# A change to a kernel

A Trainium2 kernel in Tile. Each change is traced through the code before it is run; then its result is given, and at the end why.

## The inputs

From the reference program:

~~~python
D_MODEL = 1024
BATCH = 1
SEQ = 4096
DEPTH = 1
CTX_LEN = 256
GRID_W = 64
D_HYENA = D_MODEL // 2
D_RNN = D_MODEL // 2
D_MIX = D_HYENA + D_RNN
RNN_HEADS = 8
RNN_BLOCK = D_RNN // RNN_HEADS
D_IN = 4 * D_HYENA + 2 * D_RNN
HYENA_SHORT = 3
RNN_CONV = 4
FILTER_EMB = 33
FILTER_BANDS = (FILTER_EMB - 1) // 2
FILTER_HIDDEN = 64
FILTER_TARGET = 1e-2
FAST_DECAY = 0.3
SLOW_DECAY = 1.5
RG_C = 8.0
EPS = 1e-6
kernel_name = "hyena_rglru_hybrid_dit_block"
~~~

The reference program's inputs, by name, type and shape:

~~~text
x: float32 [1, 4096, 1024]
c: float32 [1, 1024]
ctx: float32 [1, 256, 1024]
c_ctx: float32 [1024]
w_mod: float32 [1, 1024, 3072]
b_mod: float32 [1, 3072]
norm_g: float32 [1, 1024]
w_in: float32 [1, 1024, 3072]
hy_conv_w: float32 [1, 3, 1536]
hy_conv_b: float32 [1, 1536]
f_w1: float32 [1, 33, 64]
f_b1: float32 [1, 64]
f_w2: float32 [1, 64, 64]
f_b2: float32 [1, 64]
f_w3: float32 [1, 64, 64]
f_b3: float32 [1, 64]
f_w4: float32 [1, 64, 1024]
f_freq: float32 [1, 3, 64]
hy_bias: float32 [1, 512]
rg_conv_w: float32 [1, 4, 512]
rg_conv_b: float32 [1, 512]
rg_wa: float32 [1, 2, 8, 64, 64]
rg_ba: float32 [1, 2, 512]
rg_wx: float32 [1, 2, 8, 64, 64]
rg_bx: float32 [1, 2, 512]
rg_lam: float32 [1, 2, 512]
br_norm_h: float32 [1, 512]
br_norm_r: float32 [1, 512]
w_out: float32 [1, 1024, 1024]
final_g: float32 [1024]
~~~

## The kernel

This version passes the check below. Parts that the changes do not touch are left out, as marked.

~~~python
import itertools
import math
from contextlib import ExitStack
import numpy as np
import concourse.bass as bass
import concourse.tile as tile
from concourse import mybir
F32 = mybir.dt.float32
F16 = mybir.dt.float16
I32 = mybir.dt.int32
BF16 = mybir.dt.bfloat16
AF = mybir.ActivationFunctionType
OP = mybir.AluOpType
PSUM = bass.MemoryType.PSUM
DRAM = bass.MemoryType.DRAM
AX = mybir.AxisListType
T = 4096
TC = 256
D = 1024
NB = 4
WB = 12
FFT = 1.75
INV = 1.65
LAG = 3
DC = (1, 2, 2, 2.5, 2.5, 3, 3, 3.5, 3.5, 4, 5, 5)
CT = 5
ML = 1
MK = 1
FS = 10
RQ = 1
OD = 7
OP1 = (0, 0)
RL = 8
IZ = 3
OP2 = 1
OP3 = 2
PW = ()
IA = (1, 1)
FL = (2, 3)
SIDE = 64
FG = 2
OX = (0, 4, 0, 0, 0, 0, 2, 0)
ET = mybir.EngineType
MS = ()
XS = ((1, 2), (1, 2))
PB = {"mm": 3, "fa": 2, "fb": 2, "sm": 1}
FD = 4.95
XK = ((6, 9), (1, 6))
NX = 11
D0 = (8, 11, 11.5, 12, 12.5, 13, 13, 14, 16, 17, 17)
WO = (9, 13, 16)
SEQ = [(2, "zr"), (2, "x0"), (1, "x0"), (1, "zr"), (0, "x0"), (0, "zh"), (0, "zr"), (2, "zh"), (1, "zh")]
XL = [(6, "zr"), (5, "zr"), (4, "zr"), (3, "zr"), (2, "zr"), (1, "x0"), (0, "x0"), (2, "zh")]
DS = (1, 3, 3.5, 4.5, 5.5, 7, 7, 9, 9, 10)
DA = ((11, 12, 12.5, 13, 13.5, 14, 15, 15), (1, 2, 2.5, 3, 3.5, 4, 5, 6), (0, 2, 2.5, 3.5, 4.5, 6, 7, 9))
EPS = 1e-6
MAGIC = 1.5 * 2.0 ** 23
INV2PI = 1.0 / (2.0 * math.pi)
C1 = 6.28125
C2 = 2.0 * math.pi - 6.28125
PI_IN = 3.1415925
COLS = {"x0": 0, "x1": 4, "v": 8, "zh": 12, "xr": 16, "zr": 20}
def split16(a):
    hi = a.astype(np.float16)
    lo = (a - hi.astype(np.float64)).astype(np.float16)
    return hi, lo
def tables():
    f32 = np.float32
    t = {}
    quarter = D // 4
    omega = (1.0 / (f32(10000.0) ** (np.arange(quarter, dtype=f32) / f32(quarter)))).astype(f32)
    ang = (np.arange(64, dtype=f32)[:, None] * omega[None, :]).astype(f32)
    t["t_pos"] = np.concatenate([np.sin(ang), np.cos(ang)], axis=1).astype(f32)
    pos = np.arange(T, dtype=f32)
    tt = np.linspace(0.0, 1.0, T, dtype=f32)
    w = (f32(2.0 * math.pi) * pos / f32(T)).astype(f32)
    f = np.linspace(1e-4, 15, 16, dtype=f32)
    fw = (f[None, :] * w[:, None]).astype(f32)
    z = np.concatenate([tt[:, None], np.cos(fw), -np.sin(fw)], axis=1).astype(f32)
    n2 = np.arange(64)[:, None]
    j = np.arange(64)[None, :]
    pf = (64 * j + n2).reshape(-1)
    pb = (T - 64 * j - n2).reshape(-1)
    t["t_z"] = np.ascontiguousarray(np.concatenate([z[pf[:2048]], z[pf[2048:]]], axis=1).T)
    dec = np.zeros((128, 64), f32)
    dec[:64] = -tt[pf].reshape(64, 64).T
    db = np.where(pb == T, f32(-1e4), -tt[np.minimum(pb, T - 1)]).astype(f32)
    dec[64:] = db.reshape(64, 64).T
    t["t_dec"] = dec
    delta = np.abs(np.linspace(math.log(1e-2) / 1.5, math.log(1e-2) / 0.3, 512, dtype=f32))
# ... lines 91 to 142 left out
    return t
def bcast(ap, n=128):
    return bass.AP(tensor=ap.tensor, offset=ap.offset, ap=[[0, n]] + [list(p) for p in ap.ap])
class K:
    def __init__(self, tc, a, out, dbg=None):
        self.tc, self.nc, self.a, self.out, self.dbg = tc, tc.nc, a, out, dbg or {}
    def mm(self, out, lhsT, rhs, start, stop):
        self.nc.tensor.matmul(out, lhsT, rhs, start=start, stop=stop)
    def mms(self, out, lhsT, rhs, start, stop):
        with self.tc.high_priority(offset=-SIDE):
            self.mm(out, lhsT, rhs, start, stop)
    def pow2(self, pool, sumsq, m, q, tag, bufs=3):
        nc = self.nc
        h = pool.tile([128, 1], I32, name="p2h_" + tag, bufs=bufs)
        nc.vector.tensor_scalar(h, sumsq.bitcast(I32), 24, None, op0=OP.logical_shift_right)
        s = pool.tile([128, 1], I32, name="p2s_" + tag, bufs=bufs)
        nc.vector.tensor_scalar(s, h, -8388608.0, (m + 189) * 8388608.0, op0=OP.mult, op1=OP.add)
        r = pool.tile([128, 1], I32, name="p2r_" + tag, bufs=bufs)
        nc.vector.tensor_scalar(r, h, 8388608.0, (65 - m + q) * 8388608.0, op0=OP.mult, op1=OP.add)
        return s.bitcast(F32), r.bitcast(F32)
    def total(self, pool, psum, part, tag, bufs=2):
        pb = pool.tile([128, 1], BF16, name="p2b_" + tag, bufs=bufs)
        self.nc.vector.tensor_copy(pb, part)
        ps = psum.tile([128, 512], F32, name="sm", tag="sm", bufs=PB["sm"])
        self.mms(ps[:, :1], self.onesb, pb, True, True)
        t = pool.tile([128, 1], F32, name="p2t_" + tag, bufs=bufs)
        self.nc.vector.tensor_copy(t, ps[:, :1])
        return t
    def build(self):
        tc = self.tc
        with ExitStack() as es:
            self.dram = es.enter_context(tc.tile_pool(name="dram", bufs=1, space=DRAM))
            self.cp = es.enter_context(tc.tile_pool(name="cp", bufs=1))
            self.ps = es.enter_context(tc.tile_pool(name="ps", bufs=1, space=PSUM))
            dr = lambda n, s, d=F32: self.dram.tile(s, d, name=n)
            self.s1D = dr("s1D", [2, D])
            self.gD = dr("gD", [1, D])
            self.XD = [dr(f"XD{i}", [128, 2, 8, 512], F16) for i in range(6)]
            self.uD = [dr(f"uD{b}", [128, T]) for b in range(NB)]
            self.VuD = dr("VuD", [128, NB, 64, 256], F16)
# ... lines 183 to 191 left out
            self.wp = es.enter_context(tc.tile_pool(name="wp", bufs=1))
            self.xp_ = es.enter_context(tc.tile_pool(name="xq", bufs=1))
# ... lines 194 to 201 left out
    def pst(self, tag, bufs, shape=(128, 512)):
        return self.ps.tile(list(shape), F32, name=tag, tag=tag, bufs=PB[tag])
    def pull(self, gen, n=100000):
        for _ in range(n):
            if next(gen, "end") == "end":
                return
    def consts(self):
        nc, a, cp = self.nc, self.a, self.cp
        self.ident = cp.tile([128, 128], F32, name="ident")
        nc.scalar.dma_start(self.ident, a["t_id"])
        self.ones = cp.tile([128, 128], F32, name="ones")
        nc.vector.memset(self.ones, 1.0)
        self.onesb = cp.tile([128, 128], BF16, name="onesb")
        nc.vector.memset(self.onesb, 1.0)
        self.col = cp.tile([128, 110], F32, name="col")
        self.sT = cp.tile([128, 2, 8], F32, name="sT")
        self.usq = cp.tile([128, NB, 8], F32, name="usq")
        self.shl = cp.tile([128, 2, 8, 2], F16, name="shl")
        self.smax = cp.tile([128, 2], F32, name="smax")
        self.kp = cp.tile([128, 8], F32, name="kp")
        self.km = cp.tile([128, 8], F32, name="km")
        self.cs = cp.tile([128, NB], F32, name="cs")
        self.rrr = cp.tile([128, 32], F32, name="rrr")
        self.su = [None] * NB
    def ccol(self, i):
        return self.col[:, i:i + 1]
    def columns(self, pool):
        nc, a = self.nc, self.a
        rows = pool.tile([126, 128], F32, name="rows")
        nc.sync.dma_start(rows, a["rows"])
        ps = self.pst("sm", 1)
        nc.tensor.transpose(ps[:, :126], rows, self.ident[:126, :126])
        nc.scalar.activation(self.sT, ps[:, :16].rearrange("p (s k) -> p s k", s=2), AF.Silu)
        nc.vector.tensor_copy(self.col, ps[:, 16:126])
    def tap_sums(self):
        v, c = self.nc.vector, self.col
        self.sums = []
        for n, b, first in ((3, 12, 0), (4, NB, 48)):
            t = self.cp.tile([128, n + 1, b], F32, name=f"sums{n}")
# ... lines 241 to 245 left out
            if n == 4:
                v.tensor_add(t[:, n], t[:, n], tap(2))
            self.sums.append(t)
    def tap_scales(self, pool, name, j, es, be):
        nc = self.nc
        r = name == "xr"
        n, b, first = (4, NB, 48) if r else (3, 12, 0)
        k = j if r else COLS[name] + j
        bias = self.ccol((64 if r else 36) + k)
        sw = pool.tile([128, 4], F32, name="sw", bufs=WB + 4)
        nc.vector.tensor_scalar(sw[:, :n], self.col[:, first:first + b * n].rearrange("p (q b) -> p b q", b=b)[:, k, :],
                                es, None, op0=OP.mult)
        g = pool.tile([128, 5], F32, name="sg5", bufs=WB + 4)
        nc.vector.tensor_scalar(g[:, :n + 1], self.sums[int(r)].rearrange("p q b -> p b q")[:, k, :], be, bias,
                                op0=OP.mult, op1=OP.add)
        return sw, g
    def rsqrt(self, pool, ms, n, tag):
        v = self.nc.vector
        y = pool.tile([128, n], I32, name="rq_" + tag, bufs=2)
        v.tensor_scalar(y, ms.bitcast(I32), -0.5, 1597463007.0, op0=OP.mult, op1=OP.add)
        y = y.bitcast(F32)
        t = pool.tile([128, n], F32, name="rt_" + tag, bufs=2)
# ... lines 268 to 275 left out
    def mod(self, pool, ml, xp, part):
        nc, a, cp = self.nc, self.a, self.cp
        N = 256
        wm = []
        def load(ch):
            w = pool.tile([128, 8, N], F32, name="wm", bufs=4)
            for h in range(2):
                nc.sync.dma_start(w[:, 4 * h:4 * h + 4], a["w_mod"][4 * part + ch, :, 4 * h:4 * h + 4])
            wm.append(w)
        if part == 1:
            s1 = xp.tile([128, D], F32, name="s1", bufs=1)
            gr = pool.tile([2, D], F32, name="gr", bufs=1)
            nc.scalar.dma_start(gr, bcast(a["norm_g"][0], 2))
        else:
            sh32 = pool.tile([128, 8, 2], F32, name="sh32", bufs=1)
        bm = ml.tile([2, D], F32, name="bm", bufs=1)
# ... lines 292 to 295 left out
        for ch in range(5):
            if ch and part == 1:
                pb = self.pst("mm", 3)
                self.mm(pb[:, :N], self.ident[:2, 0:1].to_broadcast([2, 128]), mr, True, True)
                nc.vector.tensor_copy(s1[:, cs], pb[:, :N])
            elif ch:
                pt = self.pst("sm", 1)
# ... lines 303 to 312 left out
            mr = pool.tile([2, N], F32, name="mr", bufs=2)
            nc.vector.tensor_add(mr, ps[:2, :N], bm[:, cs])
            if part == 1:
                nc.vector.scalar_tensor_tensor(mr, mr, 1.0, gr[:, cs], op0=OP.add, op1=OP.mult)
                nc.scalar.dma_start(self.s1D[:, cs], mr)
        if part == 1:
            junk = pool.tile([128, D], F32, name="gr", bufs=1)
            self.s1, self.sx, self.rsx = s1, *self.xscale(junk, s1, 0)
            self.at(1, lambda: self.xmax(junk, 0))
            return
        q = cp.tile([128, 1], F32, name="shq")
        nc.scalar.activation(self.shl[:, 0], sh32, AF.Square, accum_out=q)
        t = self.total(cp, self.ps, q, "sh")
        s, self.rsh = self.pow2(cp, t, 15, 0, "sh", 1)
        nc.vector.tensor_scalar(self.shl[:, 0], sh32, s, None, op0=OP.mult)
        nc.vector.scalar_tensor_tensor(self.shl[:, 1], sh32, s, self.shl[:, 0], op0=OP.mult, op1=OP.subtract)
    def gate_gen(self):
        nc, a = self.nc, self.a
        for ch in range(8):
            c0 = 2048 + 128 * ch
            h = slice(128 * (ch % 2), 128 * (ch % 2) + 128)
            w = self.wp.tile([128, 8, 128], F32, name="wr", bufs=1)
            nc.sync.dma_start(w, a["w_mod"][8 + ch // 2, :, :, h])
            ps = self.pst("sm", 1)
            for k in range(8):
                self.mms(ps[:1, :128], self.sT[:, 0:1, k], w[:, k, :], k == 0, k == 7)
            bm = self.wp.tile([1, 128], F32, name="gb", bufs=1)
            nc.scalar.dma_start(bm, a["b_mod"][:, c0:c0 + 128])
            nc.vector.tensor_add(bm, ps[:1, :128], bm)
            nc.scalar.dma_start(self.gD[:, 128 * ch:128 * ch + 128], bm)
            yield
    def xscale(self, junk, s1, which):
        nc = self.nc
        q = self.cp.tile([128, 1], F32, name=f"s1q{which}")
        nc.scalar.activation(junk, s1, AF.Square, accum_out=q)
        sx, rsx = self.pow2(self.cp, q, 10, 0, f"sx{which}", 1)
        f = self.cp.tile([128, 2], F32, name=f"sxf{which}")
        for k, v in ((0, 1.0 / D), (1, EPS)):
            nc.vector.tensor_scalar(f[:, k:k + 1], rsx, rsx, v, op0=OP.mult, op1=OP.mult)
        return f, rsx
    def xmax(self, sq, which):
        self.nc.vector.tensor_reduce(self.smax[:, which:which + 1], sq, axis=AX.X, op=OP.max)
    def xload(self, pool, src, pos, xts=None, rp=None, lag=0):
        nc = self.nc
        xts = xts or [pool.tile([128, D], F32, name="xt", bufs=2) for k in range(2)]
        ss = pool.tile([128, 2], F32, name="ss", bufs=2)
        if pos is not None:
            q = nc.scalar if rp is not None or RQ else nc.sync
            rp = pool.tile([128, 2, 512], F32, name="rp", bufs=1) if rp is None else rp
            t = self.a["t_pos"]
            for h in range(2):
                q.dma_start(rp[64 * h:64 * h + 64], bass.AP(
                    tensor=t.tensor, offset=t.offset + 512 * (2 * pos + h), ap=[[0, 64], [1024, 2], [1, 512]]))
        for k in range(2):
            xt = xts[k]
            nc.sync.dma_start(xt, src[128 * k:128 * k + 128])
            if pos is not None:
                self.padd(xt[:, :512], xt[:, :512], rp[:, k])
                self.padd(xt[:, 512:], xt[:, 512:], self.cpos)
        def squares():
            with ExitStack() as es:
                if lag and IA[0]:
                    es.enter_context(self.tc.issue_after(self.eva))
                for k in range(2):
                    xh = pool.tile([128, D], F16, name="xh", bufs=2)
                    nc.scalar.activation(xh, xts[k], AF.Square, accum_out=ss[:, k:k + 1])
        if lag:
            self.at(lag, squares)
        else:
            squares()
        return xts, ss
    def xsplit(self, pool, xr, s1, sx, dsts, late=False):
        if late:
            with self.tc.issue_after(self.evd):
                self.xsplit(pool, xr, s1, sx, dsts)
            return
        nc = self.nc
        xts, ss = xr
        nc.vector.tensor_scalar(ss, ss, sx[:, 0:1], sx[:, 1:2], op0=OP.mult, op1=OP.add)
        rr = self.rsqrt(pool, ss, 2, "x")
        for k in range(2):
            xt = xts[k]
            nc.vector.scalar_tensor_tensor(xt, xt, rr[:, k:k + 1], s1, op0=OP.mult, op1=OP.mult)
            xh = pool.tile([128, D], F16, name="xh", bufs=2)
            nc.scalar.activation(xh, xt, AF.Copy)
            xl = pool.tile([128, D], F16, name="xlo", bufs=2)
            nc.gpsimd.tensor_sub(xl, xt, xh)
            nc.sync.dma_start_transpose(dsts[k][:, 0], xh)
            nc.sync.dma_start_transpose(dsts[k][:, 1], xl)
    def padd(self, out, x, y):
        self.nc.gpsimd.tensor_add(out, x, y)
    def pmul(self, out, x, y):
        self.nc.gpsimd.tensor_mul(out, x, y)
    def wprep(self, name, j, raw=None):
        nc, a, pool = self.nc, self.a, self.wp
        early = raw is not None
        if not early:
            raw = pool.tile([128, 8, 128], F32, name="wr", bufs=1)
            nc.sync.dma_start(raw, a["w_in"][COLS[name] + j])
        self.wn += 1
        wh = pool.tile([128, 2, 8, 128], F16, name="wh" if self.wn % 12 < 8 else "wz", bufs=8 if self.wn % 12 < 8 else 4)
        part = pool.tile([128, 1], F32, name="wq", bufs=WB)
        nc.scalar.activation(wh[:, 0], raw, AF.Square, accum_out=part)
        w = [wh, None, None, None, None, None]
        yield w
        t = self.total(pool, self.ps, part, "w", WB)
        s, rs = self.pow2(pool, t, 15, 0, "w", WB)
        nc.scalar.activation(wh[:, 0], raw, AF.Copy, scale=s)
        if name in PW and early:
            nc.scalar.activation(raw, raw, AF.Copy, scale=s)
            nc.gpsimd.tensor_sub(wh[:, 1], raw, wh[:, 0])
        else:
            nc.vector.scalar_tensor_tensor(wh[:, 1], raw, s, wh[:, 0], op0=OP.mult, op1=OP.subtract)
        es = pool.tile([128, 2], F32, name="es", bufs=WB)
# ... lines 427 to 435 left out
        be = pool.tile([128, 2], F32, name="be", bufs=WB)
        nc.vector.tensor_scalar(be, ps[:, :2], rs, self.rsh, op0=OP.mult, op1=OP.mult)
        w[2] = be
        if name in ("x0", "x1", "v", "xr"):
            w[5] = self.tap_scales(pool, name, j, es[:, 0:1], be[:, 0:1])
        yield w
    def inproj(self, w, xs, mid=None):
        ps = self.pst("mm", 3)
        c = 0
        for x in xs:
            n = x.shape[-1]
            i = 0
            for k in range(8):
                if mid and k == 4:
                    mid()
                for (wi, xi) in ((0, 0), (0, 1), (1, 0)):
                    self.mm(ps[:, c:c + n], w[0][:, wi, k, :], x[:, xi, k, :], i == 0, i == 23)
                    i += 1
            c += n
        return ps
    def conv(self, pool, tag, ps, w, h, i, last, halo, t, b, n=512):
# ... lines 457 to 473 left out
        halo = pool.tile([128, h], F32, name="ha" + tag, bufs=2)
        nc.scalar.activation(halo, t[:, b + n:b + n + h], AF.Identity, bias=g[:, h:h + 1])
        return halo
    def conv_down(self, pool, tag, ps, w, i, halo):
        nc = self.nc
        sw, g = w
        t = pool.tile([128, 514], F32, name="cva", bufs=2)
# ... lines 481 to 488 left out
        if i:
            halo = pool.tile([128, 2], F32, name="ha" + tag, bufs=2)
# ... lines 491 to 493 left out
        return t[:, 2 - z:e], 512 * i + 1 - z, e - 2 + z, halo
    def at(self, d, f):
        self.todo.setdefault(self.step + d, []).append(f)
    def mid(self):
        for f in self.todo.pop(self.step - 0.5, []):
            f()
    def tick(self):
        self.mid()
        for f in self.todo.pop(self.step, []):
            f()
        self.step += 1
    def prep(self, W, nm, d=1, **k):
        g = self.wprep(*nm, **k)
        W[nm] = next(g)
        self.at(d, lambda: next(g))
        self.at(2 * d, lambda: next(g))
    def xtile(self):
        return self.xp_.tile([128, 2, 8, 512], F16, name="X", bufs=2)
    def pass_a(self):
        tc, nc, a = self.tc, self.nc, self.a
        with ExitStack() as es, ExitStack() as right:
            ap = es.enter_context(tc.tile_pool(name="ap", bufs=1))
            hy = es.enter_context(tc.tile_pool(name="hy", bufs=1))
            names = [("xr", j) for j in range(NB)] + [(n, j) for j in range(NB) for n in ("x1", "v")]
            W = {}
            self.wn = -1
            X = self.xtile()
            dst = lambda X, t: [X[:, :, :, 128 * (t + k):128 * (t + k) + 128] for k in range(2)]
            tok = lambda t0: a["x"][0, 128 * t0:128 * t0 + 256]
            ml_ = tc.tile_pool(name="ml", bufs=1, side="right")
            ml = ml_.__enter__()
            sp_ = tc.tile_pool(name="start", bufs=1)
            sp = sp_.__enter__()
            if True:
                self.columns(sp)
                self.tap_sums()
                m = self.mod(sp, ml, ap, 1)
                next(m)
                self.cpos = ap.tile([128, 512], F32, name="cpos")
                for h in range(2):
                    nc.scalar.dma_start(self.cpos[64 * h:64 * h + 64], a["t_pos"])
                xt = [hy.tile([128, 1028], F32, name="xc", bufs=4)[:, :D] for k in range(3)]
                xr = [self.xload(ap, tok(0), 0, xt[:2], xt[2].rearrange("p (k c) -> p k c", k=2)),
                      self.xload(ap, tok(2), 2)]
                raw = self.xp_.tile([128, NB, 8, 128], F32, name="X", bufs=2)
                for j in range(NB):
                    nc.sync.dma_start(raw[:, j], a["w_in"][COLS["xr"] + j])
                self.pull(m)
                m = self.mod(sp, ml, ap, 0)
                next(m)
                for k in range(2):
                    self.xsplit(ap, xr[k], self.s1, self.sx, dst(X, 2 * k))
                gs = [self.wprep("xr", j, raw[:, j]) for j in range(NB)]
                for k in range(2):
                    for j, g in enumerate(gs):
                        W["xr", j] = next(g)
                self.pull(m)
                for g in gs:
                    next(g)
            def wpair(k):
                raw = sp.tile([128, 2, 8, 128], F32, name="wm", bufs=4)
                for h in range(2):
                    nc.sync.dma_start(raw[:, h], a["w_in"][COLS[names[k + h][0]] + names[k + h][1]])
                gs = [self.wprep(*names[k + h], raw[:, h]) for h in range(2)]
                for _ in range(3):
                    for h in range(2):
                        W[names[k + h]] = next(gs[h])
            def recur():
                sp_.__exit__(None, None, None)
                self.rn = es.enter_context(tc.tile_pool(name="rn", bufs=1))
                self.rnn_consts(self.rn)
                self.carry = [[None] * NB, [None] * NB]
            def filt():
                self.pull(mlp)
                ml_.__exit__(None, None, None)
                self.flt = right.enter_context(tc.tile_pool(name="flt", bufs=1, side="right"))
                g = self.filter_setup(self.flt)
                next(g)
                for d in FL:
                    self.at(d, lambda: next(g))
            mlp = self.mlp(ml)
            for k in range(4):
                self.at(k, lambda k=k: wpair(NB + 2 * k))
            self.at(3, recur)
            self.at(3, lambda: nc.sync.dma_start(self.XD[0], X0))
            X0 = X
            ctx = self.ctx_in(ap, hy, W)
            for d in (0, 1, 2, 4):
                self.at(CT + d, lambda: next(ctx))
            for k in range(10):
                self.at(ML + k // MK, lambda: self.pull(mlp, 1))
            self.at(FS, filt)
            for n in range(16):
                self.at(FS + FG + int(FD * n), lambda n=n: self.filter_group(self.flt, n))
            halo = {nm: None for nm in names}
            nb = [(n, j) for n in ("x0", "zr", "zh") for j in range(NB)]
            self.WB, self.X = {}, {}
            for i in range(8):
                xcs = []
                for k, nm in enumerate(names[4:4 + OX[i]] + names[:4] + names[4 + OX[i]:]):
                    if i < 7 and k in XK[i > 0]:
                        h = XK[i > 0].index(k)
                        if h == 0:
                            Xn = self.xtile()
                        xr = self.xload(ap, tok(4 * (i + 1) + 2 * h), 4 * (i + 1) + 2 * h, lag=XS[i > 0][0])
                        self.at(XS[i > 0][1], lambda xr=xr, d=dst(Xn, 2 * h): self.xsplit(ap, xr, self.s1, self.sx, d, IA[1]))
                        if h and i < 5:
                            self.at(XS[i > 0][1] + 1, lambda i=i, X=Xn: nc.sync.dma_start(self.XD[i + 1], X))
                    j = nm[1]
                    ps = self.inproj(W[nm], [X], self.mid)
                    p0 = 512 * i - 1 + (1 if i == 0 else 0)
                    if nm[0] == "xr":
                        if j % 2 == 0:
                            xcs.append(hy.tile([128, 1028], F32, name="xc", bufs=4))
                        t = xcs[-1]
                        n = 511 + (i > 0) + (i == 7)
                        c0 = n * (j % 2)
                        halo[nm] = self.conv(hy, f"xr{j}", ps, W[nm][5], 3, i, i == 7, halo[nm], t, c0 - (i == 0))
                        nc.sync.dma_start(self.xcD[j][:, p0:p0 + n], t[:, c0:c0 + n])
                        if j == 3:
                            for t, d in enumerate(DA[min(i, 2)]):
                                if t == 0:
                                    us = []
                                    self.at(d, lambda us=us, p0=p0, n=n, xcs=xcs: us.append(self.units_a(self.rn, p0, n, xcs)))
                                self.at(d, lambda us=us: next(us[0]))
                    else:
                        b = {"x1": 4, "v": 8}[nm[0]]
                        t = hy.tile([128, 514], F32, name="cv" + nm[0], bufs=2)
                        halo[nm] = self.conv(hy, f"{nm[0]}{j}", ps, W[nm][5], 2, i, i == 7, halo[nm], t, 0)
                        cnt = 512 - (i == 0) + (i == 7)
                        o = t[:, int(i == 0):int(i == 0) + cnt]
                        if b == 4:
                            o1 = o
                        else:
                            nc.vector.tensor_mul(o1, o1, o)
                            nc.sync.dma_start(self.uD[j][:, p0:p0 + cnt], o1)
                            nc.scalar.activation(o, o1, AF.Square, accum_out=self.usq[:, j, i:i + 1])
                    if i == 7:
                        self.prep(self.WB, nb[k])
                    self.tick()
                if i >= 6:
                    self.X[i] = X
                X = Xn
            while any(s < self.step + 8 for s in self.todo):
                self.tick()
    def ctx_in(self, ap, hy, W):
        nc, a, rn = self.nc, self.a, self.rn
        s1c = rn.tile([128, 1026], F32, name="xh", bufs=2)[:, :D]
        nc.sync.dma_start(s1c, bcast(self.s1D[1]))
        sq = rn.tile([128, 1026], F32, name="xh", bufs=2)[:, :D]
        sxc, rsxc = self.xscale(sq, s1c, 1)
        dst = [rn.tile([128, 2052], F16, name=n, bufs=2)[:, :2048].rearrange("p (x k c) -> p x k c", x=2, k=8)
               for n in ("R", "I")]
        self.xsplit(ap, self.xload(ap, a["ctx"][0], None), s1c, sxc, dst)
        yield
        self.xmax(sq, 1)
# ... lines 650 to 656 left out
        for j in range(NB):
            w = W["xr", j]
            nc.vector.tensor_scalar(w[1][:, 1:2], w[3], rsxc, None, op0=OP.mult)
            ps = self.inproj(w, dst)
            if j % 2 == 0:
                t = hy.tile([128, 1028], F32, name="xc", bufs=4)
                ctx.append(t)
            self.conv(hy, "ctx", ps, self.tap_scales(self.wp, "xr", j, w[1][:, 1:2], w[2][:, 1:2]), 3, 0, True, None,
                      t, TC * (j % 2) - 1, TC)
        us = zip(*[self.unit(rn, [(d, j) for d in range(2) for j in (2 * p, 2 * p + 1)], TC, ctx[p], lambda h: None)
                   for p in range(2)])
        for d in DC:
            self.at(d, lambda: next(us))
        yield
    def xc_scale(self, pool, W):
        nc = self.nc
        B = pool.tile([128, NB], F32, name="xb0")
        E = pool.tile([128, NB], F32, name="xb1")
        G = pool.tile([128, 16], F32, name="xb2")
        m = pool.tile([128, 1], F32, name="xb3")
        for j in range(NB):
            nc.vector.tensor_copy(B[:, j:j + 1], W["xr", j][4])
            be = W["xr", j][2]
            nc.vector.tensor_mul(G[:, 0:2], be, be)
            nc.vector.tensor_reduce(E[:, j:j + 1], G[:, 0:2], axis=AX.X, op=OP.add)
# ... lines 682 to 689 left out
        nc.vector.tensor_reduce(m, B, axis=AX.X, op=OP.add)
        self.sxr, self.rxr = self.pow2(self.cp, m, 15, 0, "xr", 1)
    def gprep(self, d, pool):
        nc, a = self.nc, self.a
        gw = self.wp.tile([128, NB, 2, 128], F32, name="wr", bufs=1)
        nc.sync.dma_start(gw, a["rg_w"][d])
        nc.vector.tensor_scalar(gw, gw, self.rxr, None, op0=OP.mult)
        gh = pool.tile([128, 2, NB, 2, 128], F16, name=f"gh{d}")
        gq = pool.tile([128, 1], F32, name=f"gq{d}")
# ... lines 699 to 705 left out
    def rnn_consts(self, pool):
        nc = self.nc
        lam = self.col[:, 84:92]
        t = lambda n: pool.tile([128, 8], F32, name=n)
# ... lines 710 to 725 left out
    def unit(self, pool, lanes, n, xc, fin, sig=None):
        nc = self.nc
        L = len(lanes)
        x2 = xc[:, :2 * n]
        xh = pool.tile([128, 2052], F16, name="xh", bufs=2)
# ... lines 731 to 734 left out
        R = pool.tile([128, 1026], F32, name="R", bufs=2)
        I = pool.tile([128, 1026], F32, name="I", bufs=2)
        for l, (d, j) in enumerate(lanes):
            for g, dst, bias in ((0, R, 68 + 4 * d + j), (1, I, 76 + 4 * d + j)):
                for q0 in range(0, n, 512):
                    m = min(512, n - q0)
                    c = n * (j % 2) + q0
                    ps = self.pst("fa" if g == 0 else "fb", 2)
                    for k, (gi, xi) in enumerate(((0, 0), (0, 1), (1, 0))):
                        self.mms(ps[:, :m], self.gh[d][:, gi, j, g, :], xh[:, 1026 * xi + c:1026 * xi + c + m], k == 0, k == 2)
                    nc.scalar.activation(dst[:, n * l + q0:n * l + q0 + m], ps[:, :m], AF.Sigmoid,
                                         bias=self.ccol(bias), scale=self.rg[d])
                if (l, g) != (L - 1, 1):
# ... lines 748 to 752 left out
        yield
        for l, (d, j) in enumerate(lanes):
            nc.scalar.activation(xc[:, n * l:n * l + n], R[:, n * l:n * l + n], AF.Tanh,
                                 scale=self.kp[:, 4 * d + j:4 * d + j + 1])
        for l, (d, j) in enumerate(lanes):
            nc.scalar.activation(R[:, n * l:n * l + n], R[:, n * l:n * l + n], AF.Exp,
                                 scale=self.km[:, 4 * d + j:4 * d + j + 1])
        Z = xc[:, :L * n]
        M = xh.bitcast(F32)[:, :L * n]
# ... lines 762 to 767 left out
        for l, (d, j) in enumerate(lanes):
            f = (lambda t: t) if d == 0 else (lambda t: t[:, ::-1])
            h, r = I[:, n * l:n * l + n], R[:, n * l:n * l + n]
            c = self.carry[d][j]
            nc.vector.tensor_tensor_scan(f(h), f(r), f(h), 0.0 if c is None else c, op0=OP.mult, op1=OP.add)
            self.carry[d][j] = self.cp.tile([128, 1], F32, name=f"car{d}{j}", bufs=2)
            nc.vector.tensor_copy(self.carry[d][j], h[:, n - 1:n] if d == 0 else h[:, 0:1])
        fin(I)
        yield
    def units_a(self, rn, p0, n, xcs):
        nc = self.nc
        def fin(js):
            def f(h):
                for l, j in enumerate(js):
                    nc.sync.dma_start(self.hfD[j][:, p0:p0 + n], h[:, n * l:n * l + n])
            return f
        return zip(*[self.unit(rn, [(0, 2 * p), (0, 2 * p + 1)], n, xcs[p], fin((2 * p, 2 * p + 1))) for p in range(2)])
    def mlp(self, pool):
        nc, a = self.nc, self.a
        ws = pool.tile([128, D], F32, name="bm", bufs=1)[:, :384].rearrange("p (l c) -> p l c", l=3)
        nc.scalar.dma_start(ws, a["f_w"])
        fc = pool.tile([128, 6], F32, name="fc")
        nc.vector.tensor_mul(fc[:, 0:3], self.col[:, 104:107], self.col[:, 107:110])
        nc.vector.tensor_copy(fc[:, 3:6], self.col[:, 107:110])
        for half in range(2):
            H = []
            for c in (2 * half, 2 * half + 1):
                z = pool.tile([66, 512], F32, name="x", bufs=4)
                nc.scalar.dma_start(z, a["t_z"][:, 512 * c:512 * c + 512])
                H.append(z)
            for l in range(3):
                for c in range(2):
                    ps = self.pst("fa" if c % 2 else "fb", 2)
                    self.mms(ps, ws[:66 if l == 0 else 128, l, :], H[c], True, True)
                    x = pool.tile([128, 512], F32, name="x", bufs=4)
                    q = pool.tile([128, 512], F32, name="q", bufs=3)
# ... lines 804 to 812 left out
            for c in (2 * half, 2 * half + 1):
                h = H[c % 2]
                hl = pool.tile([128, 2, 512], F16, name="q", bufs=3)
                nc.scalar.activation(hl[:, 0], h, AF.Copy)
                nc.vector.tensor_sub(hl[:, 1], h, hl[:, 0])
                hr = pool.tile([128, 2, 512], F16, name="q", bufs=3)
# ... lines 819 to 831 left out
    def filter_setup(self, pool):
        tc, nc, a = self.tc, self.nc, self.a
        self.st1 = pool.tile([128, 256], F16, name="st1")
        nc.scalar.dma_start(self.st1.rearrange("p (h m) -> p h m", h=2), a["t_s1"][2:4].rearrange("h p m -> p h m"))
        self.dl = pool.tile([128, 512], F32, name="dl")
        nc.scalar.dma_start(self.dl, bcast(a["t_delta"][0]))
        self.dcol = pool.tile([128, 64], F32, name="dcol")
        nc.scalar.dma_start(self.dcol, a["t_dec"])
        self.whl = pool.tile([128, 2, 512], F16, name="whl")
        self.acc = pool.tile([128, 512], F32, name="acc")
        nc.vector.memset(self.acc, 0.0)
        self.hb, self.sec = [], []
        for k in range(2):
            hb = pool.tile([128, 2, 4, 128], F16, name=f"hb{k}")
            nc.gpsimd.memset(hb, 0.0)
            self.hb.append(hb)
        tmp = pool.tile([128, 4, 512], F32, name="dec", bufs=1)
# ... lines 849 to 867 left out
    def filter_group(self, pool, g):
# ... lines 869 to 875 left out
        dec = pool.tile([128, 4, 512], F32, name="dec", bufs=1)
        for k, n in enumerate(grp):
            nc.scalar.activation(dec[:, k], self.dl, AF.Exp, scale=self.dcol[:, n:n + 1])
        for k, n in enumerate(grp):
            self.at(0.5 + k, lambda: len(self.sec) > 1 and self.sec.pop(0)())
            self.at(1 + k, lambda k=k, n=n: self.filter_row(pool, n, hb[:, :, n - n0, :], dec[:, k]))
    def filter_row(self, pool, n, hb, dec):
        nc = self.nc
        ps = self.pst("fa", 2)
        for x, (hi, wi) in enumerate(((0, 0), (0, 1), (1, 0))):
            self.mms(ps, hb[:, hi, :], self.whl[:, wi, :], x == 0, x == 2)
        kd = pool.tile([128, 512], F32, name="kd", bufs=1)
        nc.vector.tensor_mul(kd, ps, dec)
        def norm():
            nc.scalar.activation(dec, kd, AF.Abs)
            self.padd(self.acc, self.acc, dec)
# ... lines 892 to 894 left out
        kh = pool.tile([128, 2, 512], F16, name="kh", bufs=2)
# ... lines 896 to 899 left out
        def second():
            ps = self.pst("fb", 2)
            for x, (ti, ki) in enumerate(((0, 0), (0, 1), (1, 0))):
                self.mms(ps, self.st1[:, 128 * ti:128 * ti + 128], kh[:, ki, :], x == 0, x == 2)
            vo = pool.tile([128, NB, 2, 128], F16, name="vk", bufs=2)
            pv = ps.rearrange("p (b c) -> p b c", c=128)
            nc.scalar.activation(vo[:, :, 0, :], pv, AF.Copy)
            nc.vector.tensor_sub(vo[:, :, 1, :], pv, vo[:, :, 0, :])
            nc.sync.dma_start(self.VkD[:, n, :], vo.rearrange("p b h c -> p (b h c)"))
        self.sec.append(second)
        if n == 0:
            for d in (1, 2):
                self.at(d, lambda: self.sec.pop(0)())
    def filter_l1(self, pool, kd):
        nc = self.nc
# ... lines 915 to 917 left out
        self.rl = self.cp.tile([128, NB], F32, name="rl")
# ... lines 919 to 922 left out
        br = pool.tile([1, 512], F32, name="kh", bufs=2)
# ... lines 924 to 926 left out
    def pass_b(self):
        with self.tc.tile_pool(name="rnb", bufs=1) as rn, self.tc.tile_pool(name="hyb", bufs=1) as hy:
            self.blocks_b(hy, rn)
    def blocks_b(self, hy, rn):
# ... lines 931 to 933 left out
        W = self.WB
# ... lines 935 to 937 left out
        st, X = {}, self.X
        done, rate = 0.0, FFT
        for q, (i, nm) in enumerate(seq):
            if (i, nm) in XL:
                k = need.pop(0)
                X[k] = self.xtile()
                nc.sync.dma_start(X[k], self.XD[k])
            if nm == "zr":
                if not st:
                    st[i] = self.units_b(rn, i)
                    next(st[i])
                nx = [s for s in seq[q + 1:] if s[1] == "zr"]
                if nx:
                    st[nx[0][0]] = g = self.units_b(rn, nx[0][0])
                    for d in (NX,) if nx[0][0] else D0:
                        self.at(d, lambda g=g: next(g))
                for d in DS if i else ():
                    self.at(d, lambda g=st[i]: next(g))
            for j in range(NB):
                w = W[nm, j]
                def mid():
                    nonlocal done
                    self.mid()
                    done += rate / 2
                    while done >= 1:
                        done -= 1
                        self.pull(fft, 1)
                ps = self.inproj(w, [X[i]], mid)
                if nm == "zr":
                    if j % 2 == 0:
                        z = rn.tile([128, 1024], F32, name="zr", bufs=2)
# ... lines 969 to 974 left out
                else:
                    z = hy.tile([128, 512], F32, name="zh", bufs=2)
# ... lines 977 to 985 left out
                if (i, nm, j) == (0, "x0", 3):
# ... lines 987 to 989 left out
                    for d, f in zip(WO, (lambda: self.wo_load(hy, 1), lambda: self.wo_pair(1), lambda: self.wo_load(hy, 0))):
                        self.at(d, f)
        while self.todo:
            self.tick()
        self.pull(fft)
    def inv_gen(self):
        yp = self.late.enter_context(self.tc.tile_pool(name="yp", bufs=1, side="right"))
        self.Y = [[yp.tile([128, T], F32, name=f"Y{b}")] for b in range(2)]
        self.Y.append([self.wp.tile([128, D], F32, name="wh", bufs=8) for k in range(4)])
        for b in range(3):
            yield from self.inv_block([self.zbuf(yp), self.zbuf(yp), lambda: self.wp.tile([128, 8, 256], F16, name="wr", bufs=1)], b, self.Y[b])
        self.yp = yp
    def units_b(self, rn, i):
        nc = self.nc
        xcs, hfs = [], []
        for p in range(2):
            xc = rn.tile([128, 1026], F32, name="xc", bufs=2)
            hf = rn.tile([128, 1024], F32, name="hf", bufs=2)
# ... lines 1008 to 1014 left out
        def sig(p):
            def f():
                sg = rn.tile([128, 1024], F32, name="sg", bufs=1)
                nc.scalar.activation(sg, self.zr[p], AF.Sigmoid)
                self.pmul(self.zr[p], self.zr[p], sg)
            return f
# ... lines 1021 to 1031 left out
        qs = rn.tile([128, 2], F32, name="qs", bufs=2)
        sqs = rn.tile([128, 512], F32, name="sqs", bufs=1)
        for p in range(2):
# ... lines 1035 to 1041 left out
            sg = rn.tile([128, 1024], F32, name="sg", bufs=1)
# ... lines 1043 to 1047 left out
        for p in range(2):
            ht = rn.tile([128, 2, 1024], F16, name="ht", bufs=1)
# ... lines 1050 to 1053 left out
    def yscale(self, pool, i, qs, sqs, tag):
        nc = self.nc
        q = pool.tile([128, 1], F32, name="q1" + tag, bufs=2)
        nc.vector.tensor_reduce(q, qs, axis=AX.X, op=OP.add)
        t = self.total(pool, self.ps, q, "y" + tag)
        s, r = self.pow2(pool, t, 15, 0, "y" + tag, 2)
        ps = self.pst("sm", 1)
        for t in range(4):
            self.mms(ps[:, t:t + 1], sqs[:, 128 * t:128 * t + 128], self.ones[:, 0:1], True, True)
        ms = pool.tile([128, 4], F32, name="ms" + tag, bufs=2)
        nc.vector.tensor_scalar(ms, ps[:, :4], 1.0 / 512, EPS, op0=OP.mult, op1=OP.add)
        return self.rsqrt(pool, ms, 4, "y" + tag), (s, r)
    def fft_gen(self):
        tc, nc, a = self.tc, self.nc, self.a
        self.dn = self.cp.tile([128, 2, 64], F16, name="dn")
        nc.scalar.dma_start(self.dn, a["t_dn"])
        with tc.tile_pool(name="s1u", bufs=1, side="right") as pool:
            st1 = pool.tile([128, 256], F16, name="st1u")
            nc.scalar.dma_start(st1.rearrange("p (h m) -> p h m", h=2), a["t_s1"][0:2].rearrange("h p m -> p h m"))
            yield from self.s1u_gen(pool, st1)
        for b in range(NB):
            nc.vector.tensor_scalar(self.cs[:, b:b + 1], self.rl[:, b:b + 1], self.su[b], 128.0, op0=OP.mult, op1=OP.mult)
        with tc.tile_pool(name="slot", bufs=1, side="right") as pool:
            yield from self.slot_gen(pool)
    def s1u_gen(self, pool, st1):
        nc = self.nc
        for j in range(NB):
            u = pool.tile([128, T], F32, name="u", bufs=1)
            for h in range(2):
                nc.sync.dma_start(u[:, 2048 * h:2048 * h + 2048], self.uD[j][:, 2048 * h:2048 * h + 2048])
            tot = self.cp.tile([128, 1], F32, name=f"ut{j}")
# ... lines 1085 to 1087 left out
            for q in range(4):
                ua = pool.tile([128, 16, 2, 64], F16, name="ua", bufs=1)
# ... lines 1090 to 1092 left out
                ut = pool.tile([128, 16, 128], F16, name="ut", bufs=2)
                nc.sync.dma_start_transpose(ut, ua.rearrange("c n h m -> c (n h m)"))
                for g in range(4):
                    vo = pool.tile([128, 4, 2, 128], F16, name="vo", bufs=2)
# ... lines 1097 to 1106 left out
    def slot_gen(self, pool):
        nc, a = self.nc, self.a
        st = {}
        def load(s):
            vu = pool.tile([128, NB, 256], F16, name="vu", bufs=3)
            vk = pool.tile([128, 1024], F16, name="vki", bufs=3)
            tb = pool.tile([128, 4, 128], F16, name="tb", bufs=LAG + 3)
            for h in range(2):
                p = slice(64 * h, 64 * h + 64)
                nc.sync.dma_start(vu[p], self.VuD[64 * h + s].rearrange("b n e -> n b e"))
                nc.sync.dma_start(vk[p], self.VkD[64 * h + s])
            nc.sync.dma_start(tb, a["t_s2"][s])
            st[s] = (vu, vk, tb)
        def fwd(s):
# ... lines 1121 to 1130 left out
            kf = pool.tile([128, NB, 2, 64], F32, name="kf", bufs=2)
            nc.scalar.activation(kf.rearrange("p b r k -> p (b r k)"), pk, AF.Copy, scale=2.0 ** -16)
            u4 = pu.rearrange("p (b r k) -> p b r k", b=NB, r=2)
            A = pool.tile([128, NB, 2, 64], F32, name="A", bufs=2)
            B = pool.tile([128, NB, 2, 64], F32, name="B", bufs=1)
# ... lines 1136 to 1142 left out
        def post(s):
            A, tb = st[s]
            yy = pool.tile([128, NB, 2, 128], F16, name="yy", bufs=2)
            yv = A.rearrange("p b r k -> p b (r k)")
            nc.scalar.activation(yy[:, :, 0, :], yv, AF.Copy, scale=0.125)
            nc.vector.scalar_tensor_tensor(yy[:, :, 1, :], yv, 0.125, yy[:, :, 0, :], op0=OP.mult, op1=OP.subtract)
            yt = pool.tile([128, 8, 128], F16, name="yt", bufs=3)
            nc.sync.dma_start_transpose(yt, yy.rearrange("p b h k -> p (b h k)"))
            st[s] = (yt, tb)
        def inv(s):
            yt, tb = st.pop(s)
            yv = yt.rearrange("k (b h) c -> k h b c", h=2)
            ps = self.pst("fb", 2)
            for x, (ti, yi) in enumerate(((2, 0), (2, 1), (3, 0))):
                self.mms(ps, tb[:, ti, :], yv[:, yi], x == 0, x == 2)
            zo = pool.tile([128, NB, 2, 128], F16, name="zo", bufs=2)
            pv = ps.rearrange("p (b c) -> p b c", c=128)
            nc.scalar.activation(zo[:, :, 0, :], pv, AF.Copy)
            nc.vector.tensor_sub(zo[:, :, 1, :], pv, zo[:, :, 0, :])
            nc.sync.dma_start(self.ZD[:, s, :], zo.rearrange("p b h c -> p (b h c)"))
# ... lines 1163 to 1174 left out
    def zbuf(self, pool):
        return lambda: pool.tile([128, 8, 256], F16, name="oz", bufs=2)
    def pieces(self, y, t0, n):
        w = T // len(y)
        for t in range(t0, t0 + n, min(w, n)):
            yield t, y[t // w][:, t % w:t % w + min(w, n)]
# ... lines 1181 to 1203 left out
    def phase_out(self):
        tc, nc, a = self.tc, self.nc, self.a
        od = self.late.enter_context(tc.tile_pool(name="od", bufs=1))
        self.cpos = od.tile([128, 512], F32, name="cpos")
# ... lines 1208 to 1210 left out
        self.xts = [od.tile([128, D], F32, name=f"oxt{k}") for k in range(5)] + self.wraw
        order = [4 * c + t for c in range(7, -1, -1) for t in range(4)]
        xt, hrs = [], {}
        self.rd = 0
        def load(n):
            while len(xt) < min(n, 32):
                xt.append(self.oresid(od, order[len(xt)]))
        def rhalf(n):
            while self.rd < min(n, 32):
                tt = order[self.rd]
                c = tt // 4
                if c not in hrs:
                    hrs[c] = self.hload(od, c)
                load(self.rd + 1)
                self.ohalf(xt[self.rd], hrs[c], tt % 4, self.wo[1], self.rrr[:, tt:tt + 1])
                self.rd += 1
        rhalf(1)
        o2 = self.o2 = self.late.enter_context(tc.tile_pool(name="o2", bufs=1))
        self.fg = o2.tile([128, D], F32, name="fg")
        nc.scalar.dma_start(self.fg, bcast(a["final_g"]))
        self.Y.append([self.xp_.tile([128, T], F32, name="X", bufs=2)])
        inv = self.inv_block([self.zbuf(self.yp), self.zbuf(self.yp), lambda: self.wp.tile([128, 8, 256], F16, name="wr", bufs=1)][:IZ], 3, self.Y[3])
# ... lines 1233 to 1243 left out
        for n in range(32):
# ... lines 1245 to 1248 left out
            if k < 7 and t == OP1[k > 0]:
                prep = self.oprep(od, 6 - k)
                next(prep)
            self.ohalf(xt[n], hh, t, self.wo[0], rh[:, t:t + 1])
            self.ofinal(od, order[n], xt[n], 2 if n == 31 else 1)
            load(n + 10)
            rhalf(n + RL)
# ... lines 1256 to 1261 left out
    def wo_load(self, hy, r):
        nc, a = self.nc, self.a
        if r:
            self.glb = [hy.tile([128, 514], F32, name="cva", bufs=2) for h in range(2)]
# ... lines 1266 to 1268 left out
            self.wraw = [self.wp.tile([128, D], F32, name="wh", bufs=8) for b in range(NB)]
        junk = hy.tile([128, 512], F32, name="zh", bufs=2).bitcast(F16)
        q = self.cp.tile([128, NB], F32, name=f"woq{r}")
        for b, w in enumerate(self.wraw):
            r0 = 512 * r + 128 * b
            nc.sync.dma_start(w, a["w_out"][0, r0:r0 + 128, :])
# ... lines 1275 to 1279 left out
    def wo_scale(self, r):
        t = self.cp.tile([128, 1], F32, name=f"wot{r}")
        self.nc.vector.tensor_reduce(t, self.woq, axis=AX.X, op=OP.add)
        t = self.total(self.cp, self.ps, t, "wo")
        self.wos[r], self.rwo[r] = self.pow2(self.cp, t, 15, 0, f"wo{r}", 1)
    def wo_pair(self, r):
        nc = self.nc
        self.wo_scale(r)
        wo = []
        if r:
            wr = self.xtile().rearrange("p x k c -> p (x k c)").rearrange("p (b x c) -> p b x c", b=NB, x=2)
        for b in range(NB):
            w = wr[:, b] if r else self.wp.tile([128, 2, D], F16, name="wz", bufs=4)
            nc.scalar.activation(w[:, 0], self.wraw[b], AF.Copy, scale=self.wos[r])
            nc.vector.scalar_tensor_tensor(w[:, 1], self.wraw[b], self.wos[r], w[:, 0], op0=OP.mult, op1=OP.subtract)
            wo.append(w)
        self.wo[r] = wo
    def hload(self, od, c):
        hr = od.tile([128, 2, NB, 512], F16, name="hl", bufs=3)
        self.nc.scalar.dma_start(hr, self.hlD[:, c])
        return hr
    def oresid(self, od, tt):
        nc, a = self.nc, self.a
        xt = self.xts.pop(0)
        self.xts.append(xt)
        nc.scalar.dma_start(xt, a["x"][0, 128 * tt:128 * tt + 128])
        rp = od.tile([128, 512], F32, name="orp", bufs=1)
        for h in range(2):
            nc.scalar.dma_start(rp[64 * h:64 * h + 64], bcast(a["t_pos"][2 * tt + h], 64))
        self.padd(xt[:, :512], xt[:, :512], rp)
        self.padd(xt[:, 512:], xt[:, 512:], self.cpos)
        return xt
    def oprep(self, od, c):
        nc = self.nc
        t0 = 512 * c
        pool = od if c % 2 else self.yp
        zs = [pool.tile([128, 2, 512], F32, name="oz", bufs=2) for p in range(2)]
# ... lines 1317 to 1321 left out
        acc = self.o2.tile([128, 512], F32, name="oacc", bufs=1)
        for b in range(NB):
# ... lines 1324 to 1326 left out
            sq = acc if b == 0 else self.o2.tile([128, 512], F32, name="osq", bufs=2)
# ... lines 1328 to 1332 left out
        hl = od.tile([128, 2, NB, 512], F16, name="hl", bufs=3)
        qs = od.tile([128, 2], F32, name="oqs", bufs=2)
# ... lines 1335 to 1343 left out
        yield hl, rr
    def ohalf(self, xt, hl, t, w, rr):
        nc = self.nc
        for half in range(2):
            hs = slice(512 * half, 512 * half + 512)
            ps = self.pst("mm", 3)
            i = 0
            for b in range(NB):
                for (yi, wi) in ((0, 0), (0, 1), (1, 0)):
                    self.mm(ps, hl[:, yi, b, 128 * t:128 * t + 128], w[b][:, wi, hs], i == 0, i == 11)
                    i += 1
            nc.vector.scalar_tensor_tensor(xt[:, hs], ps, rr, xt[:, hs], op0=OP.mult, op1=OP.add)
    def ofinal(self, od, tt, xt, parts=1):
        nc = self.nc
        jk = od.tile([128, D], F16, name="ojk", bufs=1)
        s2 = od.tile([128, 2], F32, name="os2", bufs=2)
        hs = [slice(D // parts * k, D // parts * (k + 1)) for k in range(parts)]
        for k, h in enumerate(hs):
            nc.scalar.activation(jk[:, h], xt[:, h], AF.Square, accum_out=s2[:, k:k + 1])
        if parts == 2:
            nc.vector.tensor_add(s2[:, 0:1], s2[:, 0:1], s2[:, 1:2])
# ... lines 1365 to 1367 left out
        for h in hs:
            nc.vector.scalar_tensor_tensor(xt[:, h], xt[:, h], r2, self.fg[:, h], op0=OP.mult, op1=OP.mult)
            nc.sync.dma_start(self.out[0, 128 * tt:128 * tt + 128, h], xt[:, h])
_INS = ['x', 'c', 'ctx', 'c_ctx', 'w_mod', 'b_mod', 'norm_g', 'w_in', 'hy_conv_w', 'hy_conv_b', 'f_w1', 'f_b1',
        'f_w2', 'f_b2', 'f_w3', 'f_b3', 'f_w4', 'f_freq', 'hy_bias', 'rg_conv_w', 'rg_conv_b', 'rg_wa', 'rg_ba',
        'rg_wx', 'rg_bx', 'rg_lam', 'br_norm_h', 'br_norm_r', 'w_out', 'final_g']
def layout(g):
# ... lines 1375 to 1382 left out
    mlp = np.zeros((128, 3, 128), g['f_w1'].dtype)
    for l, n in enumerate(('f_w1', 'f_w2', 'f_w3')):
        k = g[n].shape[1]
        for h in range(2):
            mlp[k * h:k * h + k, l, 64 * h:64 * h + 64] = g[n][0]
    o['f_w'] = mlp
    gates = np.zeros((2, 128, 4, 2, 128), g['rg_wa'].dtype)
    for k, n in enumerate(('rg_wa', 'rg_wx')):
        for d in range(2):
            for h in range(8):
# ... lines 1393 to 1396 left out
def build(tc, aps, out):
    K(tc, aps, out).build()
def kernel(**inputs):
# ... lines 1400 to 1406 left out
    for n, arr in given.items():
        arrays[f"in_{n}"] = arr
        aps[n] = nc.dram_tensor(f"in_{n}", arr.shape, mybir.dt.from_np(arr.dtype), kind="ExternalInput").ap()
    out = nc.dram_tensor("out", (1, T, D), F32, kind="ExternalOutput").ap()
# ... lines 1411 to 1415 left out
~~~

## The check

Each version is built for the chip and then run in the instruction-level simulator with its race detector on. The run must end, and the outputs must be finite and agree with the reference within bounds. A version can fail by a data race, a semaphore race, a deadlock, NaN or inf, wrong values, a read of memory that it has not written, or a refusal by the build. The simulator fills memory that was never written with NaN and refuses most reads of bytes that still belong to an earlier tile. Tile gives a tile its slot at its first write; tiles of one tag take their slots in the order in which the code first writes them, while other ready work may be reordered; a deadlock over slots is found when the kernel is built. The race detector takes semaphore waits and drains, with what follows from them, as order. Queue order serves between TensorE's matmuls and transposes, except in the row-tile case below; on another engine it does not order a compute instruction's write after an earlier compute instruction's read, whatever the distance. It also counts as data races, when nothing orders them, two engines on one PSUM bank and 32-partition quadrant, reads included; two matmuls from different row tiles of one tiling mode into one bank and quadrant; and two Pool instructions in which different Q7 cores both read or both write the same 16 partitions, the cores being counted from each operand's start partition. A wait on an engine's compute instruction covers its earlier compute instructions. Most reads of SBUF or PSUM bytes last written under another tensor's name are refused, padding included.

## Change 1, to the kernel above

~~~diff
--- before.py
+++ after.py
@@ -42,10 +42,10 @@
 OX = (0, 4, 0, 0, 0, 0, 2, 0)
 ET = mybir.EngineType
 MS = ()
-XS = ((1, 2), (1, 2))
+XS = ((1, 2, 3), (1, 3, 4))
 PB = {"mm": 3, "fa": 2, "fb": 2, "sm": 1}
 FD = 4.95
-XK = ((6, 9), (1, 6))
+XK = ((5, 8), (0, 5))
 NX = 11
 D0 = (8, 11, 11.5, 12, 12.5, 13, 13, 14, 16, 17, 17)
 WO = (9, 13, 16)
@@ -352,7 +352,7 @@
         return f, rsx
     def xmax(self, sq, which):
         self.nc.vector.tensor_reduce(self.smax[:, which:which + 1], sq, axis=AX.X, op=OP.max)
-    def xload(self, pool, src, pos, xts=None, rp=None, lag=0):
+    def xload(self, pool, src, pos, xts=None, rp=None, lag=None):
         nc = self.nc
         xts = xts or [pool.tile([128, D], F32, name="xt", bufs=2) for k in range(2)]
         ss = pool.tile([128, 2], F32, name="ss", bufs=2)
@@ -366,7 +366,8 @@
         for k in range(2):
             xt = xts[k]
             nc.sync.dma_start(xt, src[128 * k:128 * k + 128])
-            if pos is not None:
+        def sums():
+            for k, xt in enumerate(xts):
                 self.padd(xt[:, :512], xt[:, :512], rp[:, k])
                 self.padd(xt[:, 512:], xt[:, 512:], self.cpos)
         def squares():
@@ -377,8 +378,11 @@
                     xh = pool.tile([128, D], F16, name="xh", bufs=2)
                     nc.scalar.activation(xh, xts[k], AF.Square, accum_out=ss[:, k:k + 1])
         if lag:
-            self.at(lag, squares)
+            self.at(lag[0], sums)
+            self.at(lag[1], squares)
         else:
+            if pos is not None:
+                sums()
             squares()
         return xts, ss
     def xsplit(self, pool, xr, s1, sx, dsts, late=False):
@@ -595,10 +599,10 @@
                         h = XK[i > 0].index(k)
                         if h == 0:
                             Xn = self.xtile()
-                        xr = self.xload(ap, tok(4 * (i + 1) + 2 * h), 4 * (i + 1) + 2 * h, lag=XS[i > 0][0])
-                        self.at(XS[i > 0][1], lambda xr=xr, d=dst(Xn, 2 * h): self.xsplit(ap, xr, self.s1, self.sx, d, IA[1]))
+                        xr = self.xload(ap, tok(4 * (i + 1) + 2 * h), 4 * (i + 1) + 2 * h, lag=XS[i > 0])
+                        self.at(XS[i > 0][2], lambda xr=xr, d=dst(Xn, 2 * h): self.xsplit(ap, xr, self.s1, self.sx, d, IA[1]))
                         if h and i < 5:
-                            self.at(XS[i > 0][1] + 1, lambda i=i, X=Xn: nc.sync.dma_start(self.XD[i + 1], X))
+                            self.at(XS[i > 0][2] + 1, lambda i=i, X=Xn: nc.sync.dma_start(self.XD[i + 1], X))
                     j = nm[1]
                     ps = self.inproj(W[nm], [X], self.mid)
                     p0 = 512 * i - 1 + (1 if i == 0 else 0)
~~~

### Trace

1. The diff, hunk by hunk.
 - Constants: `XS` goes from pairs to triples (1, 2, 3) and (1, 3, 4). `XK` goes from ((6, 9), (1, 6)) to ((5, 8), (0, 5)).
 - `xload` signature: `lag` defaults to None instead of 0.
 - `xload` body: the Pool adds of `rp` and `self.cpos` into the `xt` tiles move into `sums()`, after both `xt` DMAs.
 - `xload` end: with a lag, `sums` is queued at lag[0] and `squares` at lag[1]. Otherwise `sums` runs if `pos` is given, then `squares`.
 - `pass_a`: the whole triple is passed as `lag`, `xsplit` is queued at element 2, and the `XD` store one step later.
 - Tags touched: `xt` (bufs 2), `ss` (2), `rp` (1), `xh` (2), `xlo` (2), `rq_x` (2), `rt_x` (2), all in pool `ap`, and `X` (2).

2. Calls without a lag. The two start-up calls pass pos 0 and 2, so both run `sums()` and then `squares()` at once. Each `sums` reads `rp` and `self.cpos`, and `cpos` is loaded above the calls. The only difference is that both `xt` DMAs now precede all adds. The context call passes `pos` None, so `sums` is skipped and the unset `rp` is never indexed. `if lag and IA[0]` treats a non-empty tuple as true, as the old nonzero number was. These paths are sound.

3. New operand legality. `sums` issues the same `nc.gpsimd.tensor_add` on fp32 SBUF tiles as before, with no PSUM operand. `rp`, `xts` and `ss` are locals of the one `xload` call, so the deferred closures cannot pick up another call's tiles. The adds follow the `xt` and `rp` DMAs in the code and precede the squares, so each reader has its writer in front of it.

4. Step arithmetic. `at(d, f)` files under `self.step + d`. `tick()` runs the entries of the current step at the end of an iteration, then increments. Call the step at loop entry s. No tick lies between the `at` calls before the loop and its first iteration, so iteration k of i = 0 has step s+k, and its tick runs entries filed with d = k.
 - i = 0, h = 0: load at the start of iteration 5, sums at tick 6, squares at tick 7, split at tick 8.
 - i = 0, h = 1: load at the start of iteration 8, sums at tick 9, squares at tick 10, split at tick 11, store one tick later.
 - i > 0, h = 0: load at 0, sums 1, squares 3, split 4.
 - i > 0, h = 1: load at 5, sums 6, squares 8, split 9, store 10.

5. For i = 1 through 6, does one load meet the preceding pair? The h = 1 load at 5 comes after the split at tick 4. The next i's load at 0 comes after the split at 9. For i = 0 into i = 1, the split is at tick 11 and the next load is in iteration 12. `Xn` is complete in code order before the next i reads it. No overlap in these places.

6. For i = 0, the h = 1 load at the start of iteration 8 precedes tick 8, where the h = 0 split still uses both `xt` slots. Does that lock up? The new `xt` DMA must wait for a slot, released after the h = 0 split. The split needs `ss`, the `rq_x` and `rt_x` tiles, `xh`, `xlo`, a slot of `X` for `Xn`, and `self.evd` through `issue_after`. The printed code between the load and tick 8 holds `inproj` and `conv`, neither of which reads the new `xt`. The h = 1 first writes of `ss` and `xh` come at tick 10, behind the split. Other ready work may pass the waiting DMA, so this overlap costs time but closes no cycle. The single `rp` slot was last read at tick 6, so it is free.

7. Who else takes `xt` from `ap` during iterations 5 to 8? Before the loop: `for d in (0, 1, 2, 4): self.at(CT + d, lambda: next(ctx))` with `CT = 5`. The first `next(ctx)` therefore runs at tick 5. The part before `ctx_in`'s first `yield` contains `self.xsplit(ap, self.xload(ap, a["ctx"][0], None), s1c, sxc, dst)`. With `xts` None it allocates `pool.tile([128, D], F32, name="xt", bufs=2)` twice, in the same pool and under the same tag. Formerly the h = 0 load sat in iteration 6, after this call had written all its splitting work. It now sits at the start of iteration 5, before tick 5.

8. First writes in code order, from iteration 5:
 - `xt` A0, A1: DMAs of the h = 0 load, iteration 5.
 - `xt` C0, C1: DMAs of the context load, tick 5.
 - `xh` c0, c1: written by the context squares, tick 5, which read C0 and C1.
 - `xh` c2, c3: written by the context split, tick 5.
 - `xh` a0, a1: written by the h = 0 squares, tick 7, which read A0 and A1.
 - `xh` a2, a3: written by the h = 0 split, tick 8.
 The `xt` tag has two slots, and A0 and A1 hold both.

9. Can C0 get a slot early? A slot comes free only once all accessors of A0 or A1 are done. Those include `nc.scalar.activation(xh, xts[k], AF.Square, ...)` at tick 7 and the `scalar_tensor_tensor`, Copy and `tensor_sub` at tick 8. The squares of A0 must write `xh` a0. Tiles of one tag are first written in code order, so a0 cannot be written before c0 through c3. But c0 is written by the square of C0, which needs C0's data, which needs a slot of `xt`.

10. The cycle closes: C0's DMA waits for A0's release; A0's release waits for its square into a0; a0 waits behind c0 in tag `xh`; c0 waits for C0's data. Reordering other ready work does not help, since both tag orders are fixed.

11. Could A and C escape through other tiles? The `R` and `I` destinations and `s1c` live in `rn` and do not supply `xt` slots. The context call passes no `xts`, so it cannot use other buffers. The left-out lines of `ctx_in` come after its first `yield`, and `self.rn` was opened by `recur` at tick 3. The omitted part of `pass_a` concerns `o1`-style conv outputs, and nothing printed there renames these tags. The `ss` tag adds a second tie of the same kind: the context `ss` is first written by the squares at tick 5, before the h = 0 `ss` at tick 7.

12. Weighing. The data order of the deferred adds is sound and gives no race or wrong value. The step 6 overlap is only a delay. The clash of the iteration 5 load with the context load at tick 5 is a closed wait over slots on every schedule, and it is met while the kernel is built. The forecast is a deadlock.

Verdict before the run: it deadlocks (chance of passing: 4 in 100).

### Result

The version deadlocked.

~~~text
DeadlockException: Deadlock detected!
Tile gb_10298 (needed by I-10299, InstDMACopy from kernel.py::340) is waiting for a slot of tag 'gb' (without tag= or offset=, a tile's tag is its name) of pool 'wp' (bufs=1); all of that tag's slots are held by gb_10236.
Tile xt_1391 (needed by I-1394, InstDMACopy from kernel.py::368) is waiting for a slot of tag 'xt' (without tag= or offset=, a tile's tag is its name) of pool 'ap' (bufs=2); all of that tag's slots are held by xt_1331, xt_1332.
Tile rp_2176 (needed by I-2177, InstDMACopy from kernel.py::364) is waiting for a slot of tag 'rp' (without tag= or offset=, a tile's tag is its name) of pool 'ap' (bufs=1); all of that tag's slots are held by rp_1634.
Tile wr_7142 (needed by I-7143, InstDMACopy from kernel.py::415) is waiting for a slot of tag 'wr' (without tag= or offset=, a tile's tag is its name) of pool 'wp' (bufs=1); all of that tag's slots are held by wr_7081.
Tile wh_7083 (needed by I-7085, InstActivation from kernel.py::419) is waiting for a slot of tag 'wh' (without tag= or offset=, a tile's tag is its name) of pool 'wp' (bufs=8); all of that tag's slots are held by wh_346, wh_349, wh_352, wh_355, wh_660, wh_663, wh_798, wh_801.
Tile dec_2574 (needed by I-2575, InstActivation from kernel.py::882) is waiting for a slot of tag 'dec' (without tag= or offset=, a tile's tag is its name) of pool 'flt' (bufs=1); all of that tag's slots are held by dec_2236.
If the tiles on a line above must be live at the same time, raise bufs= for their tag or give some of them another tag.
  line 1415, in kernel: with tile.TileContext(nc) as tc:
~~~

## Trying a fix

Steps 7 to 10 found this fault: `xt_1391` at line 368 is the context load, and `xt_1331` and `xt_1332` are the h = 0 pair. Of the change, the 5 in `XK` is at fault; that load must follow tick 5, with h = 1 kept at 8.

~~~diff
--- before.py
+++ after.py
@@ -46,5 +46,5 @@
 PB = {"mm": 3, "fa": 2, "fb": 2, "sm": 1}
 FD = 4.95
-XK = ((5, 8), (0, 5))
+XK = ((6, 8), (0, 5))
 NX = 11
 D0 = (8, 11, 11.5, 12, 12.5, 13, 13, 14, 16, 17, 17)
~~~

The context tiles now precede the h = 0 tiles in `xt`, `ss` and `xh` alike. For i = 0 the h = 0 sums, squares and split fall at ticks 7, 8 and 9; h = 1 loads in iteration 8 and splits at 11, before the next block reads `X`. Its `xt` waits for tick 9, but no earlier work needs it, and `rp` is free after tick 7. No space is added. A fault hidden in the left-out lines is the remaining risk. Chance of passing: 88 in 100.

The patched version passed the check.

The run confirms that starting the first h = 0 load in iteration 6 cures the fault for the check, with the deferred `sums()` and the early loads of `XK[1]` kept; the patched version was not run on a chip. It gives up the start one iteration earlier for that load alone. "the 5 in `XK`" is loose: of its two fives, only the one in `(5, 8)` changed.

## Why change 1 failed

The rule that decides the case is the check's own: tiles of one tag are first written in the order in which the code writes them, and a slot comes free only after the last use of its tile. A deferred reader that must write a second shared tag behind a blocked tile can therefore hold a slot of the first tag for good. The message shows the wait for the slot; the half through `xh` and `ss` follows from the printed code and that rule.

Before the change `XK[0]` was `(6, 9)`, so the context load at tick 5 stood in front of the loop's first token load in each of the shared tags.

On a chip. The build stops while the instructions are being ordered, so no program exists and nothing reaches a chip.

The trace in hindsight. Steps 7 to 10 decided it and hold, with the load in iteration 5 against the context load at tick 5. Step 11's "The omitted part of `pass_a` concerns `o1`-style conv outputs" is false, because no line of `pass_a` is left out, but nothing rests on it.

Step 6 is borne out by the pass: in the patched version the h = 1 load of i = 0 still starts in iteration 8, and the h = 0 split now comes at tick 9, so the overlap is wider than the one traced and closes no cycle. The pass also runs the deferred `sums()` and the loads of `XK[1] = (0, 5)` with the change's own lags, which supports steps 3 and 5 there.

To carry over. When a load in a step-scheduled loop is moved or its consumers are deferred, list every other user of its tags, and of the tags that its consumers write, between the load and its last consumer, generators queued by step included. Then compare the first-write order of each shared tag with the slots already held.
